# A change to a kernel

A Trainium2 kernel in Tile for eight cores. Each change is traced through the code before it is run; then its result is given, and at the end why.

## The inputs

From the reference program:

~~~python
D_MODEL = 1024
BATCH = 1
SEQ = 512
DEPTH = 1
DEC_BATCH = 1
DEC_SEQ = 512
PAST_LEN = 128
MEM_LEN = 256
MLA_HEADS = 8
QK_NOPE_DIM = 64
QK_ROPE_DIM = 32
V_HEAD_DIM = 64
Q_LORA_RANK = 384
KV_LORA_RANK = 256
MLA_WIDTH = MLA_HEADS * V_HEAD_DIM
FNET_GROUPS = 4
FNET_GROUP_DIM = 128
FNET_WIDTH = FNET_GROUPS * FNET_GROUP_DIM
MIX_WIDTH = MLA_WIDTH + FNET_WIDTH
IN_WIDTH = Q_LORA_RANK + KV_LORA_RANK + QK_ROPE_DIM + FNET_WIDTH
XATTN_HEADS = 4
XATTN_HEAD_DIM = D_MODEL // XATTN_HEADS
D_FF = -(-8 * D_MODEL // (3 * 256)) * 256
ROPE_BASE = 10000.0
Q_BLOCK = 128
NORM_EPS = 1e-6
kernel_name = "hymba_mla_fnet_memory_encoder"
_drawn_inputs = setup_float32
def setup_float32(seed: int = 0) -> dict:
    key = jax.random.key(0)
    ks = jax.random.split(key, 24)
    f32 = jnp.float32
    def w(k, shape, fan_in):
        return jax.random.normal(k, shape, f32) * (fan_in ** -0.5)
    def gain(k, shape):
        return 1.0 + 0.01 * jax.random.normal(k, shape, f32)
    L = DEPTH
    return {
        "x_prompt": jax.random.normal(ks[0], (BATCH, SEQ, D_MODEL), f32),
        "x_sample": jax.random.normal(ks[1], (DEC_BATCH, DEC_SEQ, D_MODEL), f32),
        "mem_prompt": jax.random.normal(ks[2], (BATCH, MEM_LEN, D_MODEL), f32),
        "mem_sample": jax.random.normal(ks[3], (DEC_BATCH, MEM_LEN, D_MODEL), f32),
        "ln_mix_g": gain(ks[4], (L, D_MODEL)),
        "w_in": w(ks[5], (L, D_MODEL, IN_WIDTH), D_MODEL),
        "q_norm_g": gain(ks[6], (L, Q_LORA_RANK)),
        "w_uq": w(ks[7], (L, Q_LORA_RANK, MLA_HEADS * (QK_NOPE_DIM + QK_ROPE_DIM)), Q_LORA_RANK),
        "kv_norm_g": gain(ks[8], (L, KV_LORA_RANK)),
        "w_ukv": w(ks[9], (L, KV_LORA_RANK, MLA_HEADS * (QK_NOPE_DIM + V_HEAD_DIM)), KV_LORA_RANK),
        "w_fnet": w(ks[10], (L, FNET_GROUPS, FNET_GROUP_DIM, FNET_GROUP_DIM), FNET_GROUP_DIM),
        "w_out": w(ks[11], (L, MIX_WIDTH, D_MODEL), MIX_WIDTH),
        "ln_x_g": gain(ks[12], (L, D_MODEL)),
        "mem_norm_g": gain(ks[13], (L, D_MODEL)),
        "w_xq": w(ks[14], (L, D_MODEL, D_MODEL), D_MODEL),
        "w_xkv": w(ks[15], (L, D_MODEL, 2 * D_MODEL), D_MODEL),
        "w_xo": w(ks[16], (L, D_MODEL, D_MODEL), D_MODEL),
        "ln_ffn_g": gain(ks[17], (L, D_MODEL)),
        "w_gate_up": w(ks[18], (L, D_MODEL, 2 * D_FF), D_MODEL),
        "w_down": w(ks[19], (L, D_FF, D_MODEL), D_FF),
        "final_norm_g": gain(ks[20], (D_MODEL,)),
    }
def setup_float32(seed=0):
    import zlib
    import numpy as np
    out = dict(_drawn_inputs(seed))
    spreads = {}
    factors = {'ln_mix_g': 8.0,
     'q_norm_g': 8.0,
     'kv_norm_g': 8.0,
     'ln_x_g': 8.0,
     'mem_norm_g': 8.0,
     'ln_ffn_g': 8.0,
     'final_norm_g': 5.908}
    for name, (base, spread) in spreads.items():
        noise = np.random.default_rng([zlib.crc32(name.encode()), seed]).standard_normal(out[name].shape)
        drawn = base * np.exp(spread * noise) if base else spread * noise
        out[name] = __import__('jax').numpy.asarray(drawn.astype(out[name].dtype))
    for name, factor in factors.items():
        out[name] = (out[name] * factor).astype(out[name].dtype)
    return out
def setup_inputs():
    return {k: jnp.asarray(v).astype(jnp.bfloat16) for k, v in setup_float32(0).items()}
~~~

## The kernel

This version passes the check below. Parts that the changes do not touch are left out, as marked.

~~~python
# ... lines 1 to 5 stand in the diff
F32 = mybir.dt.float32
F16 = mybir.dt.float16
FR = mybir.dt.float32r
ACTF = mybir.ActivationFunctionType
OP = mybir.AluOpType
AX = mybir.AxisListType
ALL = ("core_a", "core_b", "hbm")
G8 = [list(range(8))]
D, DFF = 1024, 2816
def input_shard_spec():
    return {
# ... lines 17 to 20 left out
        "w_fnet": (None, ("core_b", "hbm"), None, None),
    }
def _tables():
    inv = 1.0 / (10000.0 ** (np.arange(0, 32, 2, dtype=np.float64) / 32))
    ang = np.arange(512, dtype=np.float64)[:, None] * inv[None, :]
    cos, sin = np.cos(ang).T, np.sin(ang).T
    cos32 = np.concatenate([cos, cos])
    sin32 = np.concatenate([-sin, sin])
    sc = 96.0 ** -0.5
    qt = np.concatenate([np.ones((64, 512)), cos32, sin32]) * sc
    kt = np.concatenate([cos32, cos32, sin32, sin32])
    rope = np.stack([qt, kt], axis=1)
    rope = rope.reshape(128, 2, 8, 64).transpose(2, 0, 1, 3).reshape(8 * 128, 128)
    n = np.arange(512)
    ph = 2 * np.pi * ((n[:, None] * n[None, :]) % 512) / 512
# ... lines 36 to 51 stand in the diff
    with tc.sbuf_pool(name="w", bufs=1) as wp, tc.sbuf_pool(name="act", bufs=1) as ap, \
            tc.sbuf_pool(name="rot", bufs=2) as rp, tc.sbuf_pool(name="slots", bufs=10) as sl, \
            tc.psum_pool(name="ps", bufs=1) as pp:
        def ps(shape, dt=F32):
            return pp.tile(shape, dt, name="mm", bufs=6)
        def pst(shape, dt=F16):
            return pp.tile(shape, dt, name="tp", bufs=2)
        def slot(shape, dt=BF):
            return sl.tile(shape, dt, name="slot")
        def a4(shape, dt):
            return ap.tile(shape, dt, name="a4", bufs=5)
        def a2(shape, dt=F16):
            return ap.tile(shape, dt, name="a2", bufs=12)
# ... lines 65 to 115 stand in the diff
        vT = wp.tile([128, 2, 8, 64], F16, name="vT")
# ... lines 117 to 133 stand in the diff
                nc.vector.tensor_reduce(ms[0:n, :], parts, AX.X, OP.add)
                nc.vector.tensor_scalar(ms[0:n, :], ms[0:n, :], 1.0 / width, 1e-6, OP.mult, OP.add)
            else:
                nc.vector.tensor_scalar(ms[0:n, :], parts, 1.0 / width, 1e-6, OP.mult, OP.add)
            r = rp.tile([128, 1], F32, name="rstd")
            nc.gpsimd.tensor_tensor(r[0:n, :], ms[0:n, :], mhalf[0:n, :], OP.pow)
            return r
# ... lines 141 to 152 stand in the diff
                nc.vector.tensor_tensor(dst[:, 1], tmp, dst[:, 0], OP.subtract)
            gm = gain("ln_mix_g")
            for j in range(2):
# ... lines 156 to 162 stand in the diff
            nc.vector.tensor_scalar(vx[:], xss[:], 1.0 / D, 1e-6, OP.mult, OP.add)
            sx = rp.tile([128, 1], F32, name="sx")
            nc.scalar.activation(sx[:], vx[:], ACTF.Sqrt)
            rx = rp.tile([128, 1], F32, name="rx")
            nc.vector.reciprocal(rx[:], sx[:])
            diag = rp.tile([128, 2, 128], F32, name="diag", bufs=1)
            nc.vector.tensor_scalar(diag[:, 0, :], ident32[:], rx[:, 0:1], None, OP.mult)
            nc.vector.tensor_scalar(diag[:, 1, :], ident32[:], vx[:, 0:1], 1e-6, OP.mult, OP.mult)
            def project(wt, c0, nb, passes):
                p = ps([128, nb, 128])
                for m in range(nb):
                    for k in range(8):
                        for a_ in range(passes):
                            nc.tensor.matmul(p[:, m, :], lhsT=wt[:, k, c0 + m * 128:c0 + (m + 1) * 128], rhs=hT[:, a_, k, :], start=(k == 0 and a_ == 0), stop=(k == 7 and a_ == passes - 1))
                return p
            pq = project(win_q, 0, 3, 2)
            bcp = ps([128, 2, 128])
            nc.tensor.matmul(bcp[:], lhsT=ones32[:], rhs=diag[:], start=True, stop=True)
# ... lines 181 to 186 stand in the diff
            mdiag = rp.tile([64, 64], F16, name="mdiag", bufs=1)
            nc.gpsimd.tensor_scalar(mdiag[:], identb[0:64, 0:64], rm[0:64, 0:1], None, OP.mult)
            wq8 = wp.tile([128, 3, 8, 128], BF, name="wq8")
            wkr = wp.tile([128, 8, 128], BF, name="wkr")
            for dst, src_, w in ((0, 256, 32), (32, 256, 32), (64, 272, 16), (80, 256, 16), (96, 272, 16), (112, 256, 16)):
                nc.gpsimd.tensor_copy(wkr[:, :, dst:dst + w], win_kv[:, :, src_:src_ + w])
# ... lines 193 to 197 left out
            def sqr(p, nb):
                sq = rp.tile([128, 3, 128], BF, name="sq")
                nc.scalar.activation(sq[:, 0:nb, :], p[:], ACTF.Square)
                return sq
            def stats(sq, nb, nm):
                s = ps([128, 128])
                for m in range(nb):
                    nc.tensor.matmul(s[:], lhsT=ones, rhs=sq[:, m, :], start=(m == 0), stop=(m == nb - 1))
                ms = rp.tile([128, 128], F32, name="lms")
                nc.vector.scalar_tensor_tensor(ms[:], s[:], 1.0 / (nb * 128), evB, OP.mult, OP.add)
                sr = rp.tile([128, 128], F32, name="lsr")
                nc.scalar.activation(sr[:], ms[:], ACTF.Sqrt)
                rr = wp.tile([128, 128], F32, name="lr_" + nm)
                nc.vector.reciprocal(rr[:], sr[:])
                return rr
            v2 = lambda t: t.rearrange("p (b t) -> p b t", b=2)
            sqq = sqr(pq, 3)
            cq = wp.tile([128, 2, 3, 128], F16, name="cq")
            ctmp = rp.tile([128, 3, 128], F32, name="ctmp")
# ... lines 217 to 222 stand in the diff
            ctmp = rp.tile([128, 3, 128], F32, name="ctmp")
            gmul(ctmp[:, 0:2], pkv[:], gain("kv_norm_g"), 128)
            krp = project(wkr, 0, 1, 2)
            rkv = stats(sqk, 2, "kv")
            nc.vector.tensor_tensor(ctmp[:, 0:2], ctmp[:, 0:2], rkv[:].unsqueeze(1).to_broadcast([128, 2, 128]), OP.mult)
# ... lines 228 to 239 stand in the diff
                for h in range(4):
                    for k in range(3):
                        for a_ in range(2):
                            nc.tensor.matmul(p[:, h, :], lhsT=wq8[:, k, 4 * j + h, :], rhs=cq[:, a_, k, :], start=(k == 0 and a_ == 0), stop=(k == 2 and a_ == 1))
                nc.vector.tensor_tensor(qsend[:, 4 * j:4 * j + 4, :], p[:], qs[:].unsqueeze(1).to_broadcast([128, 4, 128]), OP.mult)
            iq = cc.remote_dma_broadcast_einops(qr[:], qsend[:].rearrange("p s (b t) -> p s b t", b=2), remote_sem=sq_, rearrange=PB)
            kr1 = rp.tile([128, 128], F32, name="kr1", bufs=1)
            kr2 = rp.tile([128, 128], F32, name="kr2", bufs=1)
            krv = krp[:, 0, :]
            nc.vector.tensor_tensor(v2(kr1[64:128]), v2(krv[0:64]), rope[0:64, 1, :].unsqueeze(1).to_broadcast([64, 2, 64]), OP.mult)
            nc.vector.tensor_tensor(v2(kr2[64:128]), v2(krv[64:128]), rope[64:128, 1, :].unsqueeze(1).to_broadcast([64, 2, 64]), OP.mult)
            nc.gpsimd.tensor_tensor(kr1[64:128], kr1[64:128], kr2[64:128], OP.add)
            kfin = wp.tile([128, 128], FR, name="kfin")
            nc.gpsimd.tensor_tensor(kfin[64:128], kr1[64:128], rsB[64:128], OP.mult)
            ksend = a4([64, 8, 128], FR)
            vsend = a2([128, 8, 128])
            for j in range(2):
                p = ps([128, 4, 128])
                for h in range(4):
                    for k in range(2):
                        for a_ in range(2):
                            nc.tensor.matmul(p[:, h, :], lhsT=wukv[:, k, (4 * j + h) * 128:(4 * j + h + 1) * 128], rhs=ckv[:, a_, k, :], start=(k == 0 and a_ == 0), stop=(k == 1 and a_ == 1))
                nc.scalar.copy(ksend[:, 4 * j:4 * j + 4, :], p[0:64])
                gate = nc.vector.tensor_copy(vsend[64:128, 4 * j:4 * j + 4, :], p[64:128])
# ... lines 264 to 274 stand in the diff
            cc.wait_inc(sv, iv, acquire=[vT[64:128]])
            cc.wait_inc(su, iu, acquire=[ur[:]])
        def wload(nme, gate=None):
            t = [slot([128, 4, 1024]) for _ in range(2)]
            s = ins[nme][0].rearrange("(k p) n -> p k n", p=128)
            for k in range(8):
                i = ld(out=t[k // 4][:, k % 4, :], in_=s[:, k, :])
                if gate is not None:
# ... lines 283 to 289 stand in the diff
        for b in range(2):
            nc.gpsimd.tensor_copy(mT2[:, :, b], mTr[:, :, :, b * 32:b * 32 + 32].rearrange("p r k t -> p k r t"))
        kr_, vr_ = slot([128, 8, 512], F16), slot([128, 8, 512], F16)
        with tc.collective(replica_groups=G8, shared_outs=[kr_[:], vr_[:], orv[0:64], yr[:]], sems=4) as cc:
            r0, r1, so, sy = cc.sems
            kvm = a2([128, 1024])
            p = ps([128, 512])
            for k in range(8):
                nc.tensor.matmul(p[:], lhsT=wxk[:, k, :], rhs=mT2[:, k].rearrange("p b r t -> p (b r t)"), start=(k == 0), stop=(k == 7))
            nc.scalar.copy(kvm[:, 0:512], p[:])
            i0 = cc.remote_dma_broadcast_einops(kr_[:], kvm[:, 0:512], remote_sem=r0, repeat=PG)
            p = ps([128, 4, 128])
            for b in range(2):
# ... lines 303 to 309 stand in the diff
            nc.tensor.matmul(gp[:, 128:256], lhsT=sinc, rhs=wfn[:], start=True, stop=True)
            gmat = wp.tile([128, 256], F16, name="gmat")
            nc.vector.tensor_copy(gmat[:], gp[:])
            vtp = pst([128, 2, 4, 64])
            for b in range(2):
                for i in range(4):
                    nc.tensor.transpose(vtp[:, b, i, :], vT[64:128, b, 2 * i:2 * i + 2, :].rearrange("p r t -> p (r t)"), ident[64:128, 64:128])
            vtok = a2([128, 2, 4, 64])
            nc.vector.tensor_copy(vtok[:], vtp[:])
            osend = a2([64, 8, 2, 64])
            pu = a2([128, 4, 256])
            ysend = a2([128, 8, 64])
            st = {}
            its = [(b, i) for b in range(2) for i in range(4)]
            def at_s(n):
# ... lines 325 to 329 left out
                pt = rp.tile([128, 512], F16, name="pt", bufs=3)
                sm = rp.tile([128, 1], F32, name="sm", bufs=4)
                nc.scalar.activation(pt[:], sp[:], ACTF.Exp, bias=nm[:], accum_out=sm[:])
                st[n] = (pt, sm)
            def at_n(n):
                pt, sm = st[n]
                ri = rp.tile([128, 1], F32, name="ri", bufs=4)
                nc.vector.reciprocal(ri[:], sm[:])
                pn = rp.tile([128, 512], F16, name="pn", bufs=3)
                nc.vector.tensor_scalar(pn[:], pt[:], ri[:, 0:1], None, OP.mult)
                st[n] = pn
            def at_t(n):
                pn = st[n]
                tp = pst([128, 4, 128])
                for c in range(4):
                    nc.tensor.transpose(tp[:, c, :], pn[:, c * 128:(c + 1) * 128], ident)
                pT = rp.tile([128, 4, 128], F16, name="pT", bufs=3)
                (nc.vector.tensor_copy if n % 2 else nc.scalar.copy)(pT[:], tp[:])
                st[n] = pT
            def at_o(n):
                b, i = its[n]
                pT = st[n]
# ... lines 352 to 358 stand in the diff
                    t = 2 * j + i
                    nc.tensor.matmul(p[:, i, :], lhsT=ur[:, 2 * t:2 * t + 2, :].rearrange("p r t -> p (r t)"), rhs=gmat[:], start=True, stop=True)
                nc.vector.tensor_copy(pu[:, 2 * j:2 * j + 2, :], p[:])
            def four2():
                p = ps([128, 512])
                for a in range(2):
                    for t in range(4):
                        nc.tensor.matmul(p[:], lhsT=pu[:, t, a * 128:(a + 1) * 128], rhs=dft[:, t, a * 512:(a + 1) * 512], start=(a == 0 and t == 0), stop=(a == 1 and t == 3))
                nc.vector.tensor_copy(ysend[:].rearrange("p s t -> p (s t)"), p[:])
            for n in range(11):
# ... lines 369 to 378 left out
                if n == 4:
                    four2()
                    iy = cc.remote_dma_broadcast_einops(yr[:], ysend[:], remote_sem=sy, rearrange=PA)
            io = cc.remote_dma_broadcast_einops(orv[0:64], osend[:].rearrange("p s b t -> p s (b t)"), remote_sem=so, rearrange=PA)
            cc.wait_inc(r0, i0, acquire=[kr_[:]])
# ... lines 384 to 393 stand in the diff
            M = 128 if m < 2 else 96
            pair = [slot([128, 4, 1024]) for _ in range(2)]
            for r in range(0, 8, 2):
# ... lines 397 to 407 stand in the diff
        x2h = a2([128, D])
        ss2 = rp.tile([128, 2], F32, name="ss2")
        order = [4, 5, 6, 7, 0, 1, 2, 3]
        halves = [ps([128, 512]) for _ in range(2)]
        for part in range(2):
            for n in range(2):
                p = halves[n]
                cols = slice(n * 512, (n + 1) * 512)
                if part == 0:
                    nc.tensor.matmul(p[:], lhsT=identb, rhs=xt[:, cols], start=True, stop=False)
                for k in order[4 * part:4 * part + 4]:
                    nc.tensor.matmul(p[:], lhsT=(oe[:, k, :] if k < 4 else yrv[:, k - 4]), rhs=wout(k, cols), start=False, stop=(k == 3))
                if part == 1:
                    nc.scalar.copy(x2h[:, cols], p[:])
                    nc.vector.tensor_copy(x2[:, cols], p[:])
        xT = a2([128, 8, 128])
        gx = gain("ln_x_g")
        for j in range(2):
            tp = pst([128, 4, 128])
            for k in range(4):
                nc.tensor.transpose(tp[:, k, :], x2h[:, (4 * j + k) * 128:(4 * j + k + 1) * 128], ident)
            gmul(xT[:, 4 * j:4 * j + 4, :], tp[:], gx[:, 4 * j:4 * j + 4], 128)
        nc.scalar.activation(junk[:], x2h[:], ACTF.Square, accum_out=ss2[:, 0:1])
        r2 = rstd(ss2[:, 0:1], 128, D)
# ... lines 432 to 446 stand in the diff
                for b in range(2):
                    for c in range(2):
                        nc.tensor.matmul(sp[b * 64:b * 64 + 64, hh, :], lhsT=qx[:, 2 * h + c, b * 64:b * 64 + 64], rhs=kr_[:, 2 * h + c, b * 256:b * 256 + 256], start=(c == 0), stop=(c == 1))
            nm = rp.tile([128, 2], F32, name="nmx")
            nc.vector.tensor_reduce(nm[:], sp[:], AX.X, OP.max, negate=True)
            nb = rp.tile([128, 2], F32, name="nbx")
            nc.vector.tensor_scalar(nb[:], nm[:], sc2[:, 0:1], None, OP.mult)
            pt = rp.tile([128, 2, 256], F16, name="pt", bufs=3)
# ... lines 455 to 461 stand in the diff
            nc.vector.reciprocal(ri[:], sm[:])
            pn = rp.tile([128, 2, 256], F16, name="pn", bufs=3)
            for hh in range(2):
                nc.vector.tensor_scalar(pn[:, hh, :], pt[:, hh, :], ri[:, hh:hh + 1], None, OP.mult)
            tp = pst([128, 4, 128])
            for hh in range(2):
# ... lines 468 to 474 stand in the diff
                dd = 4 * j + m_
                h = dd // 2
                for b in range(2):
                    for m in range(2):
                        nc.tensor.matmul(p[:, m_, b * 64:b * 64 + 64], lhsT=vr_[:, dd, (b * 2 + m) * 128:(b * 2 + m + 1) * 128],
                                         rhs=pxT[:, h * 2 + m, b * 64:b * 64 + 64], start=(m == 0), stop=(m == 1))
            nc.scalar.copy(oxT[:, 4 * j:4 * j + 4, :], p[:])
# ... lines 482 to 552 stand in the diff
~~~

## The check

Each version is built for the chip and then run in the instruction-level simulator with its race detector on. The run must end, and the outputs must be finite and agree with the reference within bounds. A version can fail by a data race, a semaphore race, a deadlock, NaN or inf, wrong values, a read of memory that it has not written, or a refusal by the build. The simulator fills memory that was never written with NaN and refuses most reads of bytes that still belong to an earlier tile. Tile gives a tile its slot at its first write; tiles of one tag take their slots in the order in which the code first writes them, while other ready work may be reordered; a deadlock over slots is found when the kernel is built.

## Change 1, to the kernel above

~~~diff
--- before.py
+++ after.py
@@ -1,5 +1,4 @@
 import numpy as np
-import ml_dtypes
 from concourse import mybir
 import concourse.bass as bass
 BF = mybir.dt.bfloat16
@@ -36,16 +35,14 @@
     dft = np.concatenate([np.cos(ph), -np.sin(ph)], axis=1) / 256.0
     c = np.arange(128)
     pc = 2 * np.pi * ((c[:, None] * c[None, :]) % 128) / 128
-    small = np.concatenate([np.eye(128), np.cos(pc), np.sin(pc)], axis=1)
-    eye = np.concatenate([np.eye(128), np.ones((128, 128))], axis=1)
-    return rope.astype(np.float32), dft.astype(np.float16), small.astype(np.float16), eye.astype(ml_dtypes.bfloat16)
+    small = np.concatenate([np.cos(pc), np.sin(pc)], axis=1)
+    return rope.astype(np.float32), dft.astype(np.float16), small.astype(np.float16)
 def kernel(tc, ins, outs):
     nc = tc.nc
-    rope_np, dft_np, small_np, eye_np = _tables()
+    rope_np, dft_np, small_np = _tables()
     rope_d = nc.inline_tensor(rope_np, name="ropet")
     dft_d = nc.inline_tensor(dft_np, name="dftt")
     small_d = nc.inline_tensor(small_np, name="smallt")
-    eye_d = nc.inline_tensor(eye_np, name="eyet")
     pid = nc.sync.partition_id()
     PB = "R p S b t -> S p b R t"
     PA, PG = "R p S f -> S p R f", "R p f -> S p R f"
@@ -65,51 +62,72 @@
         ld = nc.sync.dma_start
         def after(inst, dep):
             tc.add_manual_dep(inst.ins, dep.ins.name, mybir.DependencyInfo(mybir.DependencyClass.Sync, mybir.DependencyReason.DATA), reason="weights behind the exchange")
+        warmt = wp.tile([128, 512], BF, name="warmt")
+        nc.vector.memset(warmt[:], 1.0)
+        ones = warmt[:, 0:128]
+        identb = wp.tile([128, 128], BF, name="identb")
+        nc.gpsimd.affine_select(identb[:], ones, [[-1, 128]], OP.is_equal, 0.0, base=0, channel_multiplier=1)
+        identb = identb[:]
+        mhalf = wp.tile([128, 1], F32, name="mhalf")
+        nc.gpsimd.memset(mhalf[:], -0.5)
+        ones32 = wp.tile([128, 128], F32, name="ones32")
+        nc.gpsimd.memset(ones32[:], 1.0)
+        tiny = wp.tile([128, 1], F32, name="tiny")
+        nc.vector.memset(tiny[:], 1.0)
+        nc.scalar.activation(tiny[:], tiny[:], ACTF.Sqrt)
+        ident32 = wp.tile([128, 128], F32, name="ident32")
+        nc.vector.tensor_copy(ident32[:], identb)
+        ident = wp.tile([128, 128], F16, name="ident")
+        nc.vector.tensor_copy(ident[:], identb)
+        ident = ident[:]
+        def warm(n):
+            p = ps([128, 512])
+            for _ in range(n):
+                nc.tensor.matmul(p[:], lhsT=ones, rhs=warmt[:], start=True, stop=True)
         xt = wp.tile([128, D], BF, name="xt")
         ld(out=xt[0:64, :], in_=ins["x_prompt"][0])
         ld(out=xt[64:128, :], in_=ins["x_sample"][0])
-        graw = wp.tile([37, 128], BF, name="graw")
-        o = 0
-        goff = {}
-        for nme, k in (("ln_mix_g", 8), ("q_norm_g", 3), ("kv_norm_g", 2), ("mem_norm_g", 8), ("ln_x_g", 8), ("ln_ffn_g", 8)):
-            nc.scalar.dma_start(out=graw[o:o + k, :], in_=ins[nme][0].rearrange("(k p) -> k p", p=128))
-            goff[nme] = (o, k)
-            o += k
-        eye = wp.tile([128, 256], BF, name="eye")
-        ld(out=eye[:], in_=eye_d[:, :])
-        identb, ones = eye[:, 0:128], eye[:, 128:256]
+        graw1 = wp.tile([8, 128], BF, name="graw1")
+        ld(out=graw1[:], in_=ins["ln_mix_g"][0].rearrange("(k p) -> k p", p=128))
         w_in = ins["w_in"][0].rearrange("(k p) n -> p k n", p=128)
         win_q = slot([128, 8, 384])
         win_kv = slot([128, 8, 288])
         win_u = slot([128, 8, 512])
         for j in range(2):
             ld(out=win_q[:, 4 * j:4 * j + 4], in_=w_in[:, 4 * j:4 * j + 4, 0:384])
-        ld(out=win_kv[:], in_=w_in[:, :, 384:672])
         mt = wp.tile([64, D], BF, name="mt")
         ld(out=mt[0:32, :], in_=ins["mem_prompt"][0])
         ld(out=mt[32:64, :], in_=ins["mem_sample"][0])
-        small = wp.tile([128, 384], F16, name="small")
-        ld(out=small[:], in_=small_d[:, :])
-        ident, cosc, sinc = (small[:, i * 128:(i + 1) * 128] for i in range(3))
+        ld(out=win_kv[:], in_=w_in[:, :, 384:672])
+        graw = wp.tile([29, 128], BF, name="graw")
+        goff = {"ln_mix_g": (0, 8)}
+        o = 0
+        for nme, k in (("mem_norm_g", 8), ("q_norm_g", 3), ("kv_norm_g", 2), ("ln_x_g", 8), ("ln_ffn_g", 8)):
+            ld(out=graw[o:o + k, :], in_=ins[nme][0].rearrange("(k p) -> k p", p=128))
+            goff[nme] = (8 + o, k)
+            o += k
         wuq = slot([128, 3, 768])
         ld(out=wuq[:], in_=ins["w_uq"][0].rearrange("(k p) n -> p k n", p=128))
+        for j in range(2):
+            ld(out=win_u[:, 4 * j:4 * j + 4], in_=w_in[:, 4 * j:4 * j + 4, 672:1184])
         wukv = slot([128, 2, 1024])
         ld(out=wukv[:], in_=ins["w_ukv"][0].rearrange("(k p) n -> p k n", p=128))
         rope = wp.tile([128, 2, 64], F32, name="rope")
         ld(out=rope[:], in_=rope_d[bass.ds(pid * 128, 128), :].rearrange("p (a t) -> p a t", a=2))
-        for j in range(2):
-            ld(out=win_u[:, 4 * j:4 * j + 4], in_=w_in[:, 4 * j:4 * j + 4, 672:1184])
+        small = wp.tile([128, 256], F16, name="small")
+        ld(out=small[:], in_=small_d[:, :])
+        cosc, sinc = (small[:, i * 128:(i + 1) * 128] for i in range(2))
+        wfn = wp.tile([128, 128], BF, name="wfn")
+        ld(out=wfn[:], in_=ins["w_fnet"][0, 0])
         w_xkv = ins["w_xkv"][0].rearrange("(k p) n -> p k n", p=128)
         wxk = wp.tile([128, 8, 128], BF, name="wxk")
         wxv = wp.tile([128, 8, 128], BF, name="wxv")
-        ld(out=wxk[:], in_=w_xkv[:, :, bass.ds(pid * 128, 128)])
-        ld(out=wxv[:], in_=w_xkv[:, :, bass.ds(pid * 128 + 1024, 128)])
-        wfn = wp.tile([128, 128], BF, name="wfn")
-        ld(out=wfn[:], in_=ins["w_fnet"][0, 0])
+        gated = [ld(out=wxk[:], in_=w_xkv[:, :, bass.ds(pid * 128, 128)]),
+                 ld(out=wxv[:], in_=w_xkv[:, :, bass.ds(pid * 128 + 1024, 128)])]
         dft = slot([128, 4, 1024], F16)
         dft_s = dft_d[:, :].rearrange("(k p) n -> p k n", p=128)
         for j in range(2):
-            ld(out=dft[:, 2 * j:2 * j + 2], in_=dft_s[:, 2 * j:2 * j + 2])
+            gated.append(ld(out=dft[:, 2 * j:2 * j + 2], in_=dft_s[:, 2 * j:2 * j + 2]))
         mTr = slot([128, 8, 8, 64], F16)
         kfull = a4([128, 8, 128], FR)
         qr = a4([128, 2, 8, 64], FR)
@@ -117,17 +135,12 @@
         ur = wp.tile([128, 8, 64], F16, name="ur")
         orv = wp.tile([128, 8, 128], F16, name="orv")
         yr = wp.tile([128, 8, 64], F16, name="yr")
-        ident32 = wp.tile([128, 128], F32, name="ident32")
-        ones32 = wp.tile([128, 128], F32, name="ones32")
-        nc.gpsimd.memset(ones32[:], 1.0)
-        mhalf = wp.tile([128, 1], F32, name="mhalf")
-        nc.gpsimd.memset(mhalf[:], -0.5)
         gT = wp.tile([128, 37], F32, name="gT")
         def gain(nme):
             a, k = goff[nme]
             return gT[:, a:a + k]
         def gmul(out, src, g, n):
-            nc.vector.tensor_tensor(out, src, g.unsqueeze(2).to_broadcast([128, g.shape[1], n]), OP.mult)
+            return nc.vector.tensor_tensor(out, src, g.unsqueeze(2).to_broadcast([128, g.shape[1], n]), OP.mult)
         def rstd(parts, n, width):
             ms = rp.tile([128, 1], F32, name="ms")
             if parts.shape[1] > 1:
@@ -141,12 +154,13 @@
         junk = rp.tile([128, D], BF, name="junk", bufs=1)
         with tc.collective(replica_groups=G8, shared_outs=[mTr[:], kfull[:], vT[64:128], qr[:], ur[:]], sems=5) as cc:
             sm_, sk, sv, sq_, su = cc.sems
+            warm(13)
             xtp = pst([128, 8, 128], BF)
             for k in range(8):
                 nc.tensor.transpose(xtp[:, k, :], xt[:, k * 128:(k + 1) * 128], identb)
             gps = pst([128, 1024], BF)
-            nc.tensor.transpose(gps[:, 0:37], graw[:], identb[0:37, 0:37])
-            nc.vector.tensor_copy(gT[:], gps[:, 0:37])
+            nc.tensor.transpose(gps[:, 0:8], graw1[:], identb[0:8, 0:8])
+            nc.vector.tensor_copy(gT[:, 0:8], gps[:, 0:8])
             hT = a4([128, 2, 8, 128], F16)
             def split(tmp, dst):
                 nc.scalar.copy(dst[:, 0], tmp)
@@ -156,7 +170,6 @@
                 tmp = rp.tile([128, 4, 128], F32, name="htmp")
                 gmul(tmp[:], xtp[:, 4 * j:4 * j + 4, :], gm[:, 4 * j:4 * j + 4], 128)
                 split(tmp[:], hT[:, :, 4 * j:4 * j + 4, :])
-            nc.vector.tensor_copy(ident32[:], identb)
             xss = rp.tile([128, 1], F32, name="xss")
             nc.scalar.activation(junk[:], xt[:], ACTF.Square, accum_out=xss[:])
             vx = rp.tile([128, 1], F32, name="vx")
@@ -181,6 +194,9 @@
             bc = wp.tile([128, 2, 128], F32, name="bc")
             nc.vector.tensor_copy(bc[:], bcp[:])
             rsB, evB = bc[:, 0, :], bc[:, 1, :]
+            gps = pst([128, 1024], BF)
+            nc.tensor.transpose(gps[:, 0:29], graw[:], identb[0:29, 0:29])
+            nc.vector.tensor_copy(gT[:, 8:37], gps[:, 0:29])
             mss = rp.tile([128, 1], F32, name="mss")
             nc.scalar.activation(junk[0:64], mt[:], ACTF.Square, accum_out=mss[0:64])
             rm = rstd(mss[0:64, :], 64, D)
@@ -217,6 +233,14 @@
             gmul(ctmp[:], pq[:], gain("q_norm_g"), 128)
             split(ctmp[:], cq[:])
             pkv = project(win_kv, 0, 2, 2)
+            mps = ps([128, 8, 64])
+            for k in range(8):
+                nc.tensor.matmul(mps[:, k, :], lhsT=mt[:, k * 128:(k + 1) * 128], rhs=mdiag[:], start=True, stop=True)
+            mT = a2([128, 8, 64])
+            mgate = gmul(mT[:], mps[:], gain("mem_norm_g"), 64)
+            for g_ in gated:
+                after(g_, mgate)
+            im = cc.remote_dma_broadcast_einops(mTr[:].rearrange("p r k t -> p r (k t)"), mT[:].rearrange("p k t -> p (k t)"), remote_sem=sm_, repeat="R p f -> S p R f")
             rq = stats(sqq, 3, "q")
             sqk = sqr(pkv, 2)
             ckv = wp.tile([128, 2, 2, 128], F16, name="ckv")
@@ -228,12 +252,12 @@
             split(ctmp[:, 0:2], ckv[:])
             qs = wp.tile([128, 128], F32, name="qs")
             nc.vector.tensor_tensor(v2(qs[:]), v2(rq[:]), rope[:, 0, :].unsqueeze(1).to_broadcast([128, 2, 64]), OP.mult)
-            mps = ps([128, 8, 64])
-            for k in range(8):
-                nc.tensor.matmul(mps[:, k, :], lhsT=mt[:, k * 128:(k + 1) * 128], rhs=mdiag[:], start=True, stop=True)
-            mT = a2([128, 8, 64])
-            gmul(mT[:], mps[:], gain("mem_norm_g"), 64)
-            im = cc.remote_dma_broadcast_einops(mTr[:].rearrange("p r k t -> p r (k t)"), mT[:].rearrange("p k t -> p (k t)"), remote_sem=sm_, repeat="R p f -> S p R f")
+            p = project(win_u, 0, 4, 1)
+            usend = a2([128, 2, 4, 64])
+            for g_ in range(2):
+                nc.vector.tensor_tensor(usend[:, g_], p[:, :, g_ * 64:g_ * 64 + 64], rsB[:, g_ * 64:g_ * 64 + 64].unsqueeze(1).to_broadcast([128, 4, 64]), OP.mult)
+            nc.scalar.activation(tiny[:], tiny[:], ACTF.Exp)
+            iu = cc.remote_dma_broadcast_einops(ur[:], usend[:].rearrange("p b g t -> p (b g) t"), remote_sem=su, rearrange=PA)
             qsend = a4([128, 8, 128], FR)
             for j in range(2):
                 p = ps([128, 4, 128])
@@ -264,11 +288,6 @@
             ik = cc.remote_dma_broadcast_einops(kfull[0:64], ksend[:], remote_sem=sk, rearrange=PA)
             ik += cc.remote_dma_broadcast_einops(kfull[64:128], kfin[64:128, :], remote_sem=sk, repeat=PG)
             iv = cc.remote_dma_broadcast_einops(vT[64:128], vsend[64:128].rearrange("p s (b t) -> p s b t", b=2), remote_sem=sv, rearrange=PB)
-            p = project(win_u, 0, 4, 1)
-            usend = a2([128, 2, 4, 64])
-            for g_ in range(2):
-                nc.vector.tensor_tensor(usend[:, g_], p[:, :, g_ * 64:g_ * 64 + 64], rsB[:, g_ * 64:g_ * 64 + 64].unsqueeze(1).to_broadcast([128, 4, 64]), OP.mult)
-            iu = cc.remote_dma_broadcast_einops(ur[:], usend[:].rearrange("p b g t -> p (b g) t"), remote_sem=su, rearrange=PA)
             cc.wait_inc(sm_, im, acquire=[mTr[:]])
             cc.wait_inc(sq_, iq, acquire=[qr[:]])
             cc.wait_inc(sk, ik, acquire=[kfull[:]])
@@ -283,7 +302,6 @@
                     after(i, gate)
             return lambda k, sl_: t[k // 4][:, k % 4, sl_]
         wout = wload("w_out", gate)
-        wxq = wload("w_xq")
         wgu = wp.tile([128, 8, 2, 352], BF, name="wgu")
         wg = ins["w_gate_up"][0].rearrange("(k p) n -> p k n", p=128)
         mT2 = slot([128, 8, 2, 8, 32], F16)
@@ -303,7 +321,8 @@
                 for m in range(2):
                     for k in range(8):
                         nc.tensor.matmul(p[:, b * 2 + m, :], lhsT=mT2[:, k, b, 4 * m:4 * m + 4, :].rearrange("p r t -> p (r t)"), rhs=wxv[:, k, :], start=(k == 0), stop=(k == 7))
-            nc.scalar.copy(kvm[:, 512:1024], p[:].rearrange("p a d -> p (a d)"))
+            kvg = nc.scalar.copy(kvm[:, 512:1024], p[:].rearrange("p a d -> p (a d)"))
+            wxq = wload("w_xq", kvg)
             i1 = cc.remote_dma_broadcast_einops(vr_[:], kvm[:, 512:1024], remote_sem=r1, repeat=PG)
             gp = ps([128, 256])
             nc.tensor.matmul(gp[:, 0:128], lhsT=cosc, rhs=wfn[:], start=True, stop=True)
@@ -352,7 +371,7 @@
                 op_ = ps([64, 128])
                 for c in range(4):
                     nc.tensor.matmul(op_[:], lhsT=vtok[:, b, c, :], rhs=pT[:, c, :], start=(c == 0), stop=(c == 3))
-                nc.scalar.copy(osend[:, 2 * i:2 * i + 2, b, :], op_[:].rearrange("p (s t) -> p s t", s=2))
+                st["o"] = nc.scalar.copy(osend[:, 2 * i:2 * i + 2, b, :], op_[:].rearrange("p (s t) -> p s t", s=2))
             def four1(j):
                 p = ps([128, 2, 256])
                 for i in range(2):
@@ -384,10 +403,11 @@
             cc.wait_inc(r1, i1, acquire=[vr_[:]])
             cc.wait_inc(sy, iy, acquire=[yr[:]])
             cc.wait_inc(so, io, acquire=[orv[0:64]])
-        wxo = wload("w_xo")
+        wxo = wload("w_xo", st["o"])
         for a in range(2):
             for j in range(2):
-                ld(out=wgu[:, 4 * j:4 * j + 4, a, :], in_=wg[:, 4 * j:4 * j + 4, bass.ds(pid * 352 + a * DFF, 352)])
+                i_ = ld(out=wgu[:, 4 * j:4 * j + 4, a, :], in_=wg[:, 4 * j:4 * j + 4, bass.ds(pid * 352 + a * DFF, 352)])
+                after(i_, st["o"])
         wdr = ins["w_down"][0].rearrange("(r x) n -> x r n", x=352)
         wdt = []
         for m in range(3):
@@ -397,11 +417,12 @@
                 ld(out=pair[r // 4][0:M, r % 4:r % 4 + 2, :], in_=wdr[m * 128:m * 128 + M, r:r + 2, :])
             wdt.append(pair)
         gfin = wp.tile([128, D], BF, name="gfin")
-        ld(out=gfin[:], in_=ins["final_norm_g"][:].unsqueeze(0).to_broadcast([128, D]))
+        i_ = ld(out=gfin[:], in_=ins["final_norm_g"][:].unsqueeze(0).to_broadcast([128, D]))
+        after(i_, st["o"])
         yrv = a2([128, 4, 128])
         nc.gpsimd.tensor_copy(yrv[:].rearrange("p g (b t) -> p g b t", b=2), yr[:].rearrange("p (b g) t -> p g b t", b=2))
+        ov = orv[0:64].rearrange("p (j two) t -> p j two t", two=2)
         oe = a2([128, 4, 128])
-        ov = orv[0:64].rearrange("p (j two) t -> p j two t", two=2)
         nc.vector.tensor_copy(oe[0:64], ov[:, :, 0, :])
         nc.vector.tensor_copy(oe[64:128], ov[:, :, 1, :])
         x2 = a4([128, D], F32)
@@ -432,15 +453,15 @@
         sc2 = rp.tile([128, 1], F32, name="sc2")
         nc.vector.tensor_scalar(sc2[:], r2[:], 1.0 / 16, None, OP.mult)
         qx = a2([128, 8, 128])
-        for j in range(2):
-            p = ps([128, 4, 128])
-            for m in range(4):
+        pxT = a2([128, 8, 128])
+        oxT = a2([128, 8, 128])
+        sts = {}
+        qp = [ps([128, 4, 128]) for _ in range(2)]
+        def xq(j, m0, m1):
+            for m in range(m0, m1):
                 for k in range(8):
-                    nc.tensor.matmul(p[:, m, :], lhsT=wxq(k, slice((4 * j + m) * 128, (4 * j + m + 1) * 128)), rhs=xT[:, k, :], start=(k == 0), stop=(k == 7))
-            nc.scalar.copy(qx[:, 4 * j:4 * j + 4, :], p[:])
-        pxT = a2([128, 8, 128])
-        sts = []
-        for j in range(2):
+                    nc.tensor.matmul(qp[j][:, m, :], lhsT=wxq(k, slice((4 * j + m) * 128, (4 * j + m + 1) * 128)), rhs=xT[:, k, :], start=(k == 0), stop=(k == 7))
+        def xs(j):
             sp = ps([128, 2, 256])
             for hh in range(2):
                 h = 2 * j + hh
@@ -455,7 +476,17 @@
             sm = rp.tile([128, 2], F32, name="smx")
             for hh in range(2):
                 nc.scalar.activation(pt[:, hh, :], sp[:, hh, :], ACTF.Exp, bias=nb[:, hh:hh + 1], scale=sc2[:, 0:1], accum_out=sm[:, hh:hh + 1])
-            sts.append((pt, sm))
+            sts[j] = (pt, sm)
+        xq(0, 0, 4)
+        nc.scalar.copy(qx[:, 0:4, :], qp[0][:])
+        xq(1, 0, 2)
+        xs(0)
+        xq(1, 2, 4)
+        nc.vector.tensor_copy(qx[:, 4:8, :], qp[1][:])
+        warm(2)
+        xs(1)
+        nc.scalar.activation(tiny[:], tiny[:], ACTF.Silu)
+        warm(4)
         for j in range(2):
             pt, sm = sts[j]
             ri = rp.tile([128, 2], F32, name="rix")
@@ -468,7 +499,6 @@
                 for m in range(2):
                     nc.tensor.transpose(tp[:, hh * 2 + m, :], pn[:, hh, m * 128:(m + 1) * 128], ident)
             nc.vector.tensor_copy(pxT[:, 4 * j:4 * j + 4, :], tp[:])
-        oxT = a2([128, 8, 128])
         for j in range(2):
             p = ps([128, 4, 128])
             for m_ in range(4):
@@ -482,71 +512,120 @@
         x3 = a4([128, D], F32)
         x3h = a2([128, D])
         ss3 = rp.tile([128, 2], F32, name="ss3")
-        halves = [ps([128, 512]) for _ in range(2)]
-        for n in range(2):
-            p = halves[n]
-            cols = slice(n * 512, (n + 1) * 512)
-            for k in range(8):
-                nc.tensor.matmul(p[:], lhsT=oxT[:, k, :], rhs=wxo(k, cols), start=(k == 0), stop=(k == 7))
-            nc.vector.tensor_tensor(x3[:, cols], p[:], x2[:, cols], OP.add)
-            nc.scalar.activation(junk[:, cols], x3[:, cols], ACTF.Square, accum_out=ss3[:, n:n + 1])
-            nc.vector.tensor_copy(x3h[:, cols], x3[:, cols])
-        xg = [slot([128, 8, 8, 64], F16) for _ in range(2)]
-        arv = [wp.tile([128, 8, 128], F16, name=f"arv{m}") for m in range(3)]
-        with tc.collective(replica_groups=G8, shared_outs=[xg[0][:], xg[1][:], arv[0][:], arv[1][:], arv[2][0:96]], sems=5) as cc:
+        xg = [slot([128, 2, 8, 4, 64], F16) for _ in range(2)]
+        arv = [wp.tile([128, 3, 8, 64], F16, name=f"arv{b}") for b in range(2)]
+        rsg = wp.tile([128, 8, 128], F32, name="rsg")
+        MB = (128, 128, 96)
+        with tc.collective(replica_groups=G8, shared_outs=[xg[0][:], xg[1][:], rsg[:], arv[0][:], arv[1][:]], sems=8) as cc:
+            fT = a2([128, 2, 2, 4, 64])
+            gf = gain("ln_ffn_g")
+            xinc = {}
+            for n in range(2):
+                p = ps([128, 512])
+                cols = slice(n * 512, (n + 1) * 512)
+                for k in range(8):
+                    nc.tensor.matmul(p[:], lhsT=oxT[:, k, :], rhs=wxo(k, cols), start=(k == 0), stop=(k == 7))
+                nc.vector.tensor_tensor(x3h[:, cols], p[:], x2[:, cols], OP.add)
+                tp = pst([128, 4, 128])
+                for k in range(4):
+                    nc.tensor.transpose(tp[:, k, :], x3h[:, (4 * n + k) * 128:(4 * n + k + 1) * 128], ident)
+                for b in range(2):
+                    gmul(fT[:, n, b], tp[:, :, b * 64:b * 64 + 64], gf[:, 4 * n:4 * n + 4], 64)
+                    xinc[b, n] = cc.remote_dma_broadcast_einops(xg[b][:, n].rearrange("p r k t -> p r (k t)"), fT[:, n, b].rearrange("p k t -> p (k t)"), remote_sem=cc.sems[2 * n + b], repeat=PG)
+                nc.vector.tensor_tensor(x3[:, cols], p[:], x2[:, cols], OP.add)
+                nc.scalar.activation(junk[:, cols], x3h[:, cols], ACTF.Square, accum_out=ss3[:, n:n + 1])
             r3 = rstd(ss3[:], 128, D)
-            d3 = rp.tile([128, 128], F16, name="d3", bufs=1)
-            nc.vector.tensor_scalar(d3[:], ident, r3[:, 0:1], None, OP.mult)
-            fT = a2([128, 2, 8, 64])
-            gf = gain("ln_ffn_g")
-            incs = []
-            for b in range(2):
+            d3 = rp.tile([128, 128], F32, name="d3", bufs=1)
+            nc.vector.tensor_scalar(d3[:], ident32[:], r3[:, 0:1], None, OP.mult)
+            rp_ = pst([128, 128], F32)
+            nc.tensor.matmul(rp_[:], lhsT=ones32[:], rhs=d3[:], start=True, stop=True)
+            rs3 = wp.tile([128, 128], F32, name="rs3")
+            nc.scalar.copy(rs3[:], rp_[:])
+            ir = cc.remote_dma_broadcast_einops(rsg[:], rs3[:], remote_sem=cc.sems[4], repeat=PG)
+            warm(8)
+            for n in range(2):
+                for b in range(2):
+                    cc.wait_inc(cc.sems[2 * n + b], xinc[b, n], acquire=[xg[b][:, n]])
+            cc.wait_inc(cc.sems[4], ir, acquire=[rsg[:]])
+            def gu_mm(b, m, kh, pair):
+                M = MB[m]
+                for a in range(2):
+                    for k in range(4 * kh, 4 * kh + 4):
+                        nc.tensor.matmul(pair[a][0:M], lhsT=wgu[:, k, a, m * 128:m * 128 + M], rhs=xg[b][:, kh, :, k % 4, :], start=(k == 0), stop=(k == 7))
+            ainc = [[], []]
+            def gu_out(b, m, pair):
+                M = MB[m]
+                rs = rsg[0:M, :, b * 64:b * 64 + 64]
+                gn = rp.tile([128, 8, 64], F16, name="gn", bufs=2)
+                nc.vector.tensor_tensor(gn[0:M], pair[0][0:M], rs, OP.mult)
+                sg = rp.tile([128, 8, 64], F16, name="sg", bufs=2)
+                nc.scalar.activation(sg[0:M], gn[0:M], ACTF.Silu)
+                nc.gpsimd.tensor_tensor(sg[0:M], sg[0:M], rs, OP.mult)
+                asend = a2([128, 8, 64])
+                nc.vector.tensor_tensor(asend[0:M], pair[1][0:M], sg[0:M], OP.mult)
+                sem = 5 if b == 0 else (6 if m < 2 else 7)
+                ainc[b].append(cc.remote_dma_broadcast_einops(arv[b][0:M, m], asend[0:M], remote_sem=cc.sems[sem], rearrange=PA))
+            def new_pair():
+                return [ps([128, 8, 64]) for _ in range(2)]
+            pairs = [new_pair() for _ in range(3)]
+            for kh in range(2):
+                for m in range(3):
+                    gu_mm(0, m, kh, pairs[m])
+                    if kh == 1:
+                        gu_out(0, m, pairs[m])
+            def gu1(m):
+                pair = new_pair()
+                for kh in range(2):
+                    gu_mm(1, m, kh, pair)
+                gu_out(1, m, pair)
+            def down(b):
                 p = ps([128, 8, 64])
-                for k in range(8):
-                    nc.tensor.matmul(p[:, k, :], lhsT=x3h[:, k * 128:(k + 1) * 128], rhs=d3[:, b * 64:b * 64 + 64], start=True, stop=True)
-                gmul(fT[:, b], p[:], gf, 64)
-                incs.append(cc.remote_dma_broadcast_einops(xg[b][:].rearrange("p r k t -> p r (k t)"), fT[:, b].rearrange("p k t -> p (k t)"), remote_sem=cc.sems[b], repeat=PG))
-            for b in range(2):
-                cc.wait_inc(cc.sems[b], incs[b], acquire=[xg[b][:]])
-            incs = []
-            for m in range(3):
-                M = 128 if m < 2 else 96
-                asend = a2([128, 8, 2, 64])
-                for b in range(2):
-                    pg, pu_ = ps([128, 8, 64]), ps([128, 8, 64])
-                    for a, p in ((0, pg), (1, pu_)):
-                        for k in range(8):
-                            nc.tensor.matmul(p[0:M], lhsT=wgu[:, k, a, m * 128:m * 128 + M], rhs=xg[b][:, :, k, :], start=(k == 0), stop=(k == 7))
-                    sg = rp.tile([128, 8, 64], F16, name="sg", bufs=2)
-                    nc.scalar.activation(sg[0:M], pg[0:M], ACTF.Silu)
-                    nc.vector.tensor_tensor(asend[0:M, :, b, :], pu_[0:M], sg[0:M], OP.mult)
-                incs.append(cc.remote_dma_broadcast_einops(arv[m][0:M], asend[0:M].rearrange("p s b t -> p s (b t)"), remote_sem=cc.sems[2 + m], rearrange=PA))
-            for m in range(3):
-                M = 128 if m < 2 else 96
-                cc.wait_inc(cc.sems[2 + m], incs[m], acquire=[arv[m][0:M]])
+                for m in range(3):
+                    M = MB[m]
+                    for d in range(8):
+                        for r in range(8):
+                            nc.tensor.matmul(p[:, d, :], lhsT=wdt[m][r // 4][0:M, r % 4, d * 128:(d + 1) * 128], rhs=arv[b][0:M, m, r, :],
+                                             start=(m == 0 and r == 0 and d == 0), stop=(m == 2 and r == 7), skip_group_check=True)
+                return p
+            gu1(0)
+            cc.wait_inc(cc.sems[5], sum(ainc[0]), acquire=[arv[0][:]])
+            gu1(1)
+            dn0 = down(0)
+            gu1(2)
+            cc.wait_inc(cc.sems[6], sum(ainc[1][0:2]), acquire=[arv[1][:, 0:2]])
+            cc.wait_inc(cc.sems[7], ainc[1][2], acquire=[arv[1][:, 2]])
         ya = [slot([128, 8, 512]) for _ in range(2)]
+        x4 = a4([128, D], F32)
+        ss4 = rp.tile([128, 2], F32, name="ss4")
+        yo = a2([128, D], BF)
         with tc.collective(replica_groups=G8, shared_outs=[ya[0][:], ya[1][:]], sems=2) as cc:
-            dps = [ps([128, 512]) for _ in range(2)]
-            for m in range(3):
-                M = 128 if m < 2 else 96
-                for r in range(8):
-                    for n in range(2):
-                        nc.tensor.matmul(dps[n][:], lhsT=arv[m][0:M, r, :], rhs=wdt[m][r // 4][0:M, r % 4, n * 512:(n + 1) * 512], start=(m == 0 and r == 0), stop=(m == 2 and r == 7))
-            x4 = a4([128, D], F32)
-            ss4 = rp.tile([128, 2], F32, name="ss4")
+            def tail(b, p):
+                q = slice(b * 64, b * 64 + 64)
+                dT = a2([128, 8, 64])
+                nc.scalar.copy(dT[:], p[:])
+                tp = pst([128, 1024])
+                for d in range(8):
+                    nc.tensor.transpose(tp[q, d * 128:(d + 1) * 128], dT[:, d, :], ident)
+                for n in range(2):
+                    cols = slice(n * 512, (n + 1) * 512)
+                    nc.vector.tensor_tensor(x4[q, cols], tp[q, cols], x3[q, cols], OP.add)
+                    nc.scalar.activation(junk[q, cols], x4[q, cols], ACTF.Square, accum_out=ss4[q, n:n + 1])
+                ms = rp.tile([128, 1], F32, name="ms")
+                nc.vector.tensor_reduce(ms[q], ss4[q], AX.X, OP.add)
+                nc.vector.tensor_scalar(ms[q], ms[q], 1.0 / D, 1e-6, OP.mult, OP.add)
+                r = rp.tile([128, 1], F32, name="rstd")
+                nc.gpsimd.tensor_tensor(r[q], ms[q], mhalf[q], OP.pow)
+                inc = 0
+                for n in range(2):
+                    cols = slice(n * 512, (n + 1) * 512)
+                    nc.vector.scalar_tensor_tensor(yo[q, cols], x4[q, cols], r[q, 0:1], gfin[q, cols], OP.mult, OP.mult)
+                    inc += cc.remote_dma_broadcast_einops(ya[n][q], yo[q, cols], remote_sem=cc.sems[b], repeat=PG)
+                return inc
+            i0 = tail(0, dn0)
+            dn1 = down(1)
+            cc.wait_inc(cc.sems[0], i0, acquire=[ya[0][0:64], ya[1][0:64]])
+            i1 = tail(1, dn1)
+            cc.wait_inc(cc.sems[1], i1, acquire=[ya[0][64:128], ya[1][64:128]])
+        for b in range(2):
             for n in range(2):
-                cols = slice(n * 512, (n + 1) * 512)
-                nc.vector.tensor_tensor(x4[:, cols], dps[n][:], x3[:, cols], OP.add)
-                nc.scalar.activation(junk[:, cols], x4[:, cols], ACTF.Square, accum_out=ss4[:, n:n + 1])
-            r = rstd(ss4[:], 128, D)
-            yo = a2([128, D], BF)
-            incs = []
-            for n in range(2):
-                cols = slice(n * 512, (n + 1) * 512)
-                nc.vector.scalar_tensor_tensor(yo[:, cols], x4[:, cols], r[:, 0:1], gfin[:, cols], OP.mult, OP.mult)
-                incs.append(cc.remote_dma_broadcast_einops(ya[n][:], yo[:, cols], remote_sem=cc.sems[n], repeat=PG))
-            for n in range(2):
-                cc.wait_inc(cc.sems[n], incs[n], acquire=[ya[n][:]])
-        for n in range(2):
-            for b in range(2):
                 ld(out=outs[b][0].rearrange("(r p) n -> p r n", p=64)[:, :, n * 512:(n + 1) * 512], in_=ya[n][b * 64:b * 64 + 64])
~~~

### Trace

1. Hunks in order.
- The `eye` table goes and `small` shrinks to two matrices. `warmt`, `identb`, `ident32`, `ident`, `tiny` are made on chip.
- The gains split into `graw1` and `graw`, and the loads are reordered. `wxk`, `wxv`, `dft` are collected in `gated`.
- `warm(13)` is added, and `gps` is used twice.
- The `mps`/`mT` send and the `win_u` projection move up, and `gated` waits for `mgate`.
- `wxq`, `wxo`, `wgu`, `gfin` loads get later gates.
- Cross attention interleaves `qp`, `xs` and `warm`.
- The FFN uses new `xg`, `arv[b]`, `rsg`, `rs3`, F32 `d3`, `gn` and eight semaphores.
- The down projection becomes `down(b)`, and the ending becomes `tail(b, p)`.

2. Constants. `affine_select(identb[:], ones, [[-1, 128]], OP.is_equal, 0.0, base=0, channel_multiplier=1)` keeps 1 where p - j is 0, an identity. `ident32` and `ident` copy it. `warmt` is filled before its slice `ones` is read. `tiny` is set to 1 before Sqrt, and its Exp and Silu values stay finite.

3. Gains. The first transpose fills `gT[:, 0:8]`. Offsets are then mem 8, q 16, kv 19, ln_x 21, ln_ffn 29, ending at 37. `graw` has 29 rows, and `gT[:, 8:37]` takes 29 columns. The second transpose stands before the first `gain("q_norm_g")`. Closed by those widths.

4. Does `after(g_, mgate)` form a cycle? `mgate` reads `mps` and `gT`, which need `mt`, `mdiag` and `graw`, none of them gated. In slot order the tiles are `win_q`, `win_kv`, `wuq`, `win_u`, `wukv`, `dft`, `mTr`, so `mTr` comes behind the gated `dft`. If one entry instruction claimed `mTr`, `kfull` and `qr` together, `hT` would wait behind it through tag `a4`, and `mgate` behind `hT` through tag `mm`. The printed lines do not show whether claims are joint, so this remains a risk and not a finding.

5. Later slots. After `dft`, `mTr` and `mT2` finish, the holders are `wout` 2, `kr_`, `vr_`, `wxq` 2, `wxo` 2, plus two of the six `wdt` tiles: 10. `wout` and `wxq` release four for the rest of `wdt`. `xg` takes the two of `kr_` and `vr_`, whose last readers come before it. `ya` can take those of `wxo` after the x3 matmuls. No cycle there.

6. PSUM. `mm` has six banks and `tp` two. `qp` plus one or two `sp` tiles and a warm tile fit. `pairs` takes all six banks with kh=0. With kh=1, `gu_out(0, 0, ...)` reads the first two, which then serve `gu1(0)`. `dn0` holds one bank through `gu1(2)`, leaving five. The `tp` tiles of [128, 1024] F16 are 2048 bytes, one bank.

7. Accumulation in `down`. The first trip m=0, d=0, r=0 has start set. At m=0, d=1, r=0 start is false. The Trainium skill's PSUM page says that the first start clears the bits of the bank over the written quadrants, and a later matmul overwrites where the bit is clear. Columns 64 to 127 are therefore overwritten, then added to at r=1. At m=1 all columns add, and the last trip m=2, r=7 reads 96 rows of both operands. This gives the right sum.

8. FFN values. `fT` carries x3h times gain, without the row factor. `rs3` broadcasts that factor over partitions, and `rsg[0:M, :, b*64:b*64+64]` is [M, 8, 64] in core and token order. The output is up·rs·silu(gate·rs), the same function as before. Sending `xg[b][:, n]` as four chunks matches the read `xg[b][:, kh, :, k % 4, :]`.

9. Semaphores. Indices 2n+b use 0 to 3, one send each. Index 4 carries `rsg`, and 5 carries three sends waited as their sum. Index 6 carries m=0,1, and 7 carries m=2. In the last collective each index serves one b with two sends, summed. No wait stands for part of a shared count. `arv[b]` rows 96 to 127 of m=2 are acquired but never read by a matmul.

10. Tail. For b=1, `tp[64:128]` receives transposes of 64 tokens, and `x3[q]`, `mhalf[q]` and `gfin[q]` match those partitions. GpSimd operands `gn`, `sg`, `rs`, `ms` and `r` are all in SBUF.

11. Is there space? Growth per partition: `rsg` 4096, `gn` 2·1024, `warmt` 1024, `rs3` 512, `identb` 256, `ident` 256, `graw1` 256, `d3` +256, `tiny` 32, less `eye` 512 and `small` 256. Net 7968 bytes. That is not small, so the total is formed.

12. Rotating large tags: slots 10·8192 = 81920, `a4` 5·4096 = 20480, `a2` 12·2048 = 24576. Sum 126976.

13. Pool `w`, printed tiles. Constants and gains: `warmt` 1024, `identb` 256, `mhalf` 32, `ones32` 512, `tiny` 32, `ident32` 512, `ident` 256, `graw1` 256, `graw` 256, `gT` 160: 3296. Loads: `xt` 2048, `mt` 2048, `rope` 512, `small` 512, `wfn` 256, `wxk` and `wxv` 4096: 9472. Received: `vT` 2048, `ur` 1024, `orv` 2048, `yr` 1024: 6144. Projection: `bc` 1024, `wq8` 6144, `wkr` 2048, `lr_` 1024, `cq` 1536, `ckv` 1024, `qs` 512, `kfin` 512: 13824. Later: `wgu` 11264, `gmat` 512, `gfin` 2048, `arv` 6144, `rsg` 4096, `rs3` 512: 24576. Sum 57312.

14. Pool `rot`: `junk` 2048, `diag` 1024, `htmp` 4096, `mdiag` 128, `sq` 1536, `lms` and `lsr` 2048, `ctmp` 3072, `kr1` and `kr2` 1024, `pt`, `pn`, `pT` 9216, `d3` 512, `sg` 2048, `gn` 2048: 28800. Fifteen small names with two buffers at 32 bytes give 960. `sm`, `ri` at four buffers and `nm` add about 320 to 384. Sum about 30144.

15. Total 126976 + 57312 + 30144 = 214432. The Trainium skill's SBUF page gives 224 KiB active less 16 KiB of descriptor scratch, about 208 KiB, or about 212,800 bytes. The total is over by about 1,600. With small tiles unpadded it drops by about 1,200 to about 213,200, still about 400 over. The earlier kernel, at 214432 - 7968 = 206464, fits. Left-out lines can only add tiles. All four SBUF pools are open together, and the tags do not share bytes.

16. Weighing. Arithmetic, accumulation groups and semaphore counts close. The slot order around the gated `dft` is possible trouble only. The space total exceeds the stated room by a narrow margin on every schedule, and allocation comes before any run. The forecast is a build refusal for lack of SBUF. The doubt is whether the full 16 KiB scratch is reserved in this build.

Verdict before the run: the build refuses it (chance of passing: 42 in 100).

### Result

The version was refused by the build.

~~~text
ValueError: Not enough space for pool "slots" with 80 kb per partition, max_allocated=0 in MemoryType.SB. There was 78.4375 kb per partition left
Pool allocated at kernel.py:58
~~~

## Trying a fix

Step 15 found this fault. The message's 80 kb is step 12's `slots` tag, ten times 8192 bytes; 78.4375 kb is left after the other three pools, a shortage of 1600 bytes. Single-buffering `htmp`, whose 4096 bytes step 14 counts, returns 2048.

~~~diff
--- before.py
+++ after.py
@@ -168,5 +168,5 @@
             gm = gain("ln_mix_g")
             for j in range(2):
-                tmp = rp.tile([128, 4, 128], F32, name="htmp")
+                tmp = rp.tile([128, 4, 128], F32, name="htmp", bufs=1)
                 gmul(tmp[:], xtp[:, 4 * j:4 * j + 4, :], gm[:, 4 * j:4 * j + 4], 128)
                 split(tmp[:], hT[:, :, 4 * j:4 * j + 4, :])
~~~

The space left becomes 80.4375 kb against the 80 kb asked, a margin of 448 bytes. The second `gmul` into `htmp` only waits for the first `split`, which needs nothing later, so one buffer cannot deadlock. The main risk is hidden behind the refusal: `mTr` takes its slot after the gated `dft`, and a joint claim with `kfull` and `qr` could close a cycle through `hT` and `mgate`. Passing is somewhat more likely than not. Chance of passing: 62 in 100.

The patched version deadlocked.

~~~text
concourse.bass_interp.DeadlockException: Deadlock detected!
Tile htmp_208 (needed by I-209, InstTensorTensor from kernel.py::143) is waiting for a slot of tag 'htmp' (without tag= or offset=, a tile's tag is its name) of pool 'rot' (bufs=1); all of that tag's slots are held by htmp_204.
If the tiles on a line above must be live at the same time, raise bufs= for their tag or give some of them another tag.
Core 0, ins I-160, InstDMACopy from kernel.py::125 deadlocked waiting for instruction I-354, InstTensorTensor from kernel.py::143 to complete in instruction I-160
Core 0, ins I-161, InstDMACopy from kernel.py::126 deadlocked waiting for instruction I-354, InstTensorTensor from kernel.py::143 to complete in instruction I-161
Core 0, ins I-161, InstDMACopy from kernel.py::126 deadlocked waiting for instruction I-160, InstDMACopy from kernel.py::125 to start in instruction I-161
[cut]
~~~

### A second try, on top of the first

The space refusal is gone; a deadlock that it hid now shows, the risk named in step 4. I-209, the second `gmul` in `htmp`, waits because `htmp_204` is held; two buffers would only move that block. I-160 and I-161, loads at lines 125 and 126, wait for I-354, `mgate`; the message is cut after them. The likely cycle: the collective's entry claims `mTr`, `kfull` and `qr` together; `mTr` comes behind the gated `dft` in the slots tag; `hT` comes behind `kfull` and `qr` in `a4`, so `split` cannot release `htmp_204`; `mgate` needs `mps`, behind `pq`, which reads `hT`. The lines adding `after(g_, mgate)` set it off. A repair that keeps the gate can put the gated first writes after the entry: they move behind `mgate`.

~~~diff
--- before.py
+++ after.py
@@ -123,10 +123,5 @@
         wxk = wp.tile([128, 8, 128], BF, name="wxk")
         wxv = wp.tile([128, 8, 128], BF, name="wxv")
-        gated = [ld(out=wxk[:], in_=w_xkv[:, :, bass.ds(pid * 128, 128)]),
-                 ld(out=wxv[:], in_=w_xkv[:, :, bass.ds(pid * 128 + 1024, 128)])]
-        dft = slot([128, 4, 1024], F16)
         dft_s = dft_d[:, :].rearrange("(k p) n -> p k n", p=128)
-        for j in range(2):
-            gated.append(ld(out=dft[:, 2 * j:2 * j + 2], in_=dft_s[:, 2 * j:2 * j + 2]))
         mTr = slot([128, 8, 8, 64], F16)
         kfull = a4([128, 8, 128], FR)
@@ -239,4 +234,9 @@
             mT = a2([128, 8, 64])
             mgate = gmul(mT[:], mps[:], gain("mem_norm_g"), 64)
+            gated = [ld(out=wxk[:], in_=w_xkv[:, :, bass.ds(pid * 128, 128)]),
+                     ld(out=wxv[:], in_=w_xkv[:, :, bass.ds(pid * 128 + 1024, 128)])]
+            dft = slot([128, 4, 1024], F16)
+            for j in range(2):
+                gated.append(ld(out=dft[:, 2 * j:2 * j + 2], in_=dft_s[:, 2 * j:2 * j + 2]))
             for g_ in gated:
                 after(g_, mgate)
~~~

`mTr` now takes the sixth of ten slots without waiting, so the entry can finish, `hT` gets its `a4` slot, and `mgate` can run before the moved loads. The loads stay gated, and their readers all stand later in the code. Space is unchanged, with 448 bytes over. The remaining risk is another hidden fault in the later collectives or in values, and that the cut message held a different cycle; the repair is still likely to pass. Chance of passing: 75 in 100.

The patched version passed the check.

The build now fits and the deadlock is gone; the patched version was not run on a chip. The patch cures both faults and keeps the gate. It gives up the overlap of two `htmp` buffers, and 448 bytes remain. The first forecast's "needs nothing later, so one buffer cannot deadlock" is false as reasoning: `split` needs a slot for `hT`. The joint claim stays inferred.

## Why change 1 failed

Space: pools that are open together share one partition, and the last must fit in what the others leave. The Trainium skill's SBUF page gives the limit, about 208 KiB. The four pools need 214432 bytes, and the change adds 7968 of them. The kernel before the change thus needed 206464, which is what protected it.

Slots: tiles of one tag are first written in code order. A gated first write therefore holds back every later tile of its tag. If the gate's own producer depends on what such a tile lets start, no schedule exists, and more space does not help. Before the change the loads of `dft` waited for no `mgate`, so `mTr` could be claimed without it. With `dft` coded behind `mgate`, the gate stays and `mTr` stands ahead of it. That the entry claims its buffers jointly is inferred from the deadlock and its cure, since no printed line shows it. The two loads that the message names are those of `wxk` and `wxv`; no run moved the `dft` loads alone, so its place in the cycle is inferred too.

On a chip. The build refuses this version, so no program exists and nothing reaches a chip.

The trace in hindsight. Steps 11 to 15 decided the refusal, with the right cause. Their padded total, 214432, less the 1600 that the message shows missing leaves 212832, about 208 KiB. The result settles the doubt over the scratch: the reserve counts.

Step 10 says "GpSimd operands `gn`", but Vector writes `gn` and Scalar reads it; the GpSimd multiply takes `sg` and `rs`.

Step 4 saw the second fault and left it "a risk and not a finding", and step 16 called it "possible trouble only". Once the pools fitted, the build did deadlock with the gated loads waiting for `mgate`. The patched version no longer has that order, since `dft` is claimed after `mgate`, and it passed.

To carry over. When a change adds tiles to pools that are open together, add up every tag times its buffers in bytes against about 208 KiB per partition, net of removed tiles. Here a net growth of 7968 bytes, most of it from `rsg` and `gn`, left the last pool 1600 short. When a change gates a load, check also that no later tile of the load's tag is needed to produce the gate.
